# A change to a kernel

A Trainium2 kernel in raw Bass. Each change is traced through the code before it is run; then its result is given, and at the end why.

## The inputs

From the reference program:

~~~python
D_MODEL = 1024
BATCH = 1
SEQ = 512
DEPTH = 1
S5_GROUPS = 16
S5_GROUP_DIM = 16
S5_WIDTH = S5_GROUPS * S5_GROUP_DIM
S5_STATE = 64
S5_DT_MIN = 1e-3
S5_DT_MAX = 1e-1
MLSTM_HEADS = 4
MLSTM_HEAD_DIM = 96
MLSTM_WIDTH = MLSTM_HEADS * MLSTM_HEAD_DIM
MLSTM_CHUNK = 128
CONV_WIDTH = 4
FOX_HEADS = 6
FOX_HEAD_DIM = 64
FOX_WIDTH = FOX_HEADS * FOX_HEAD_DIM
FOX_BLOCK = 128
N_BRANCHES = 3
FFN_HIDDEN = -(-8 * D_MODEL // (3 * 256)) * 256
EPS = 1e-6
IN_SIZES = (S5_WIDTH,
            MLSTM_WIDTH,
            MLSTM_WIDTH,
            MLSTM_WIDTH,
            MLSTM_HEADS,
            MLSTM_HEADS,
            FOX_WIDTH,
            FOX_WIDTH,
            FOX_WIDTH,
            FOX_HEADS,
            N_BRANCHES * D_MODEL)
N_IN = S5_WIDTH + 3 * MLSTM_WIDTH + 2 * MLSTM_HEADS + 3 * FOX_WIDTH + FOX_HEADS + N_BRANCHES * D_MODEL
kernel_name = 'hybrid_s5_mlstm_fox_adaln'
~~~

The reference program's inputs, by name, type and shape:

~~~text
x: float32 [1, 512, 1024]
c: float32 [1, 1024]
mod_w: float32 [1, 1024, 6144]
mod_b: float32 [1, 6144]
norm1_g: float32 [1, 1024]
norm2_g: float32 [1, 1024]
w_in: float32 [1, 1024, 5646]
b_in: float32 [1, 5646]
s5_a_re: float32 [1, 16, 64]
s5_a_im: float32 [1, 16, 64]
s5_log_dt: float32 [1, 16]
s5_b_re: float32 [1, 16, 64, 16]
s5_b_im: float32 [1, 16, 64, 16]
s5_c_re: float32 [1, 16, 16, 64]
s5_c_im: float32 [1, 16, 16, 64]
s5_d: float32 [1, 256]
s5_w_glu: float32 [1, 256, 256]
mlstm_conv_w: float32 [1, 4, 384]
mlstm_conv_b: float32 [1, 384]
mlstm_wq: float32 [1, 4, 96, 96]
mlstm_wk: float32 [1, 4, 96, 96]
mlstm_norm_g: float32 [1, 384]
w_up_s5: float32 [1, 256, 1024]
w_up_mlstm: float32 [1, 384, 1024]
w_up_fox: float32 [1, 384, 1024]
w_out: float32 [1, 1024, 1024]
ffn_w1: float32 [1, 1024, 2816]
ffn_w3: float32 [1, 1024, 2816]
ffn_w2: float32 [1, 2816, 1024]
final_g: float32 [1024]
~~~

## The kernel

This version passes the check below. Parts that the changes do not touch are left out, as marked.

~~~python
import math
from contextlib import ExitStack
import concourse.bass as bass
from concourse import mybir
F32 = mybir.dt.float32
F32R = mybir.dt.float32r
I32 = mybir.dt.int32
ALU = mybir.AluOpType
ACT = mybir.ActivationFunctionType
AX = mybir.AxisListType
P = 128
D = 1024
KB = D // P
# ... lines 14 to 19 left out
NS5 = S5W // GD * NST // P
MH, MD = 4, 96
# ... lines 22 to 25 left out
MAGIC = 1.5 * 2.0 ** 23
TWO_PI = 2.0 * math.pi
C1 = 6.28125
C2 = 0.0019352436065673828
C3 = TWO_PI - C1 - C2
# ... lines 31 to 57 left out
def build(nc, x, c, mod_w, mod_b, norm1_g, norm2_g, w_in, b_in, a_re, a_im, log_dt, b_re, b_im,
# ... lines 59 to 61 left out
    with es:
# ... lines 63 to 66 left out
        def sem(name):
            return es.enter_context(nc.semaphore(name))
# ... lines 69 to 76 left out
        ident = sm("ident", [P])
# ... lines 78 to 85 left out
        sp = sm("sp", [26, NS5])
        spi = sm("spi", [NS5], I32)
        th_hi_r = sm("th_hi_r", [NS5], F32R)
# ... lines 89 to 93 left out
        epst = sm("epst", [1])
        halfpi = sm("halfpi", [1])
        warm = sm("warm", [1])
        sel = sm("sel", [10], F32R)
        warm2 = sm("warm2", [1])
# ... lines 99 to 107 left out
        assert small[0] <= 7, small[0]
# ... lines 109 to 117 left out
        tab_c = at("tab_c", [P, NS5, L], F32, 67)
        tab_s = at("tab_s", [P, NS5, L], F32, 83)
# ... lines 120 to 131 left out
        X = 131
# ... lines 133 to 138 left out
        tpos = at("tpos", [P, L], F32, X + 11.5)
        bT = at("bT", [P, 2, NS5, P], F32, X + 13.5)
# ... lines 141 to 146 left out
        Z = X + 29.5
# ... lines 148 to 160 left out
        negm = at("negm", [MH, L], F32, Z + 38.125)
        bsrc = at("bsrc", [P, 2, NS5, GD], F32, Z + 38.125)
        bbar = at("bbar", [P, 2, NS5 * GD], F32, Z + 39.125)
# ... lines 164 to 168 left out
        tmpp = at("tmpp", [P, L], F32, Z + 44.125)
        macc = at("macc", [P, 2, 256], F32, Z + 44.125)
        modrow = at("modrow", [1, 2, 512], F32, Z + 32.125)
        assert Z + 46.125 <= 207.5
# ... lines 173 to 183 left out
        mt = [at("mt0", [P, 3, L], F32, 115), at("mt1", [P, 3, L], F32, X)]
# ... lines 185 to 192 left out
        sil = at("sil", [P, 2, L], F32, 159)
        aa = at("aa", [P, 2, L], F32, 163)
# ... lines 195 to 201 left out
        assert 171 <= XT
        ps = [es.enter_context(nc.psum_tensor(f"bank{i}", [P, 512], F32)) for i in range(8)]
# ... lines 204 to 232 left out
        s_g2mm = sem("gate2_columns")
        s_modc = sem("mod_columns_ready")
        s_ssq = sem("x_square_sums")
        s_std = sem("std_ready")
        s_xn = sem("x_normalised")
        s_xt = sem("x_transposed")
        s_xnc = sem("x_transposed_copied")
        s_hhi = sem("h_hi_ready")
        s_hs = sem("h_in_float32")
        s_hlo = sem("h_lo_ready")
        s_evac = sem("w_in_chunk_out")
# ... lines 244 to 249 stand in the diff
        s_btc = sem("s5_b_copied")
        s_ct = sem("s5_c_transposed")
        s_ctc = sem("s5_c_placed")
        s_bu = sem("s5_bu_done")
        s_buc = sem("s5_bu_copied")
        s_pool = sem("s5_pool_products")
        s_scan = sem("s5_scans")
        s_state = sem("s5_states")
        s_ymm = sem("s5_y_accumulated")
        s_ypre = sem("s5_y_pre")
        s_gelu = sem("s5_gelu")
        s_glu = sem("s5_glu_product")
        s_glut = sem("s5_glu_tanh")
# ... lines 263 to 268 stand in the diff
        s_conv = sem("conv_ready")
        s_convt = sem("conv_tanh")
        s_cx = sem("conv_silu")
        s_vt = sem("v_transposed")
        s_vc = sem("v_copied")
        s_pad = sem("padding_zeroed")
        s_mqk = sem("mlstm_qk_product")
        s_mqkc = sem("mlstm_qk_copied")
        s_ms = sem("mlstm_scores")
        s_md = sem("mlstm_decay_arguments")
        s_me = sem("mlstm_decays")
# ... lines 280 to 302 left out
        s_x2t = sem("x_retransposed")
        s_x2c = sem("x_retransposed_copied")
        s_up = sem("w_up_gated")
        s_sum = sem("merged_sum")
        s_mhi = sem("merged_hi")
        s_mlo = sem("merged_lo")
        s_col = sem("columns_out")
        s_sq = sem("squares_ready")
        s_sqa = sem("squares_accumulated")
        s_sqmm = sem("squares_summed")
        s_dg = sem("rstd_diagonal")
# ... lines 314 to 320 stand in the diff
        s_sil = sem("silu_ready")
        s_ahi = sem("act_hi_ready")
        s_alo = sem("act_lo_ready")
        s_gf = sem("final_gain_loaded")
        s_fin = sem("x2_transposed")
        s_og = sem("out_gain_applied")
        s_oa = sem("out_first_half_ready")
        s_ot = sem("out_second_half_ready")
        s_out = sem("out_stored")
        block = es.enter_context(nc.Block())
        def win_cols(kind, i):
# ... lines 332 to 341 left out
        assert row == P
        SLOT_LOADS = {}
        count = [0, 0, 0, 0]
        for s in range(S_F1):
            count[s % 4] += 16 * (3 if s == 0 or S_UP <= s < S_OUT else 1)
            SLOT_LOADS[s] = count[s % 4]
        for s in range(S_F1, S_F2 + 24):
            SLOT_LOADS[s] = SLOT_LOADS[s - 4] + 16
        assert S_F1 % 4 == 1 and S_F2 % 4 == 1
        (DT, MAG, EM1, ANG, TH, KQ, SN, SH, CM1, PP, QQ, DEN, CR, CI, T1, T2, THP, TLO, POL,
         T3) = range(20)
# ... lines 353 to 358 stand in the diff
        H2_POOL = (2, 5)
        BT_BANK = (2, 3, 6, 1)
        FBANK = (0, 1, 2, 3, 7, 4, 5, 0)
        @block.sync
        def _(sp_):
            sp_.wait_ge(s_zero, 1)
            sp_.dma_start(rows2[96:104, :], row_view(c[0], 8)).then_inc(s_rows, 16)
            sp_.dma_start(rows2[0:8, :], a_re.rearrange("(i g) n -> i (g n)", g=2)).then_inc(s_rows, 16)
            sp_.dma_start(rows2[32:40, :], a_im.rearrange("(i g) n -> i (g n)", g=2)).then_inc(s_rows, 16)
            sp_.dma_start(ldt2[64:72, :], log_dt.rearrange("(i g) -> i g", g=2)).then_inc(s_rows, 16)
            for src, n, r in ROWS1[5:]:
# ... lines 370 to 405 left out
            for e in range(2 * KB):
# ... lines 407 to 420 left out
                for d in range(12):
# ... lines 422 to 425 left out
                    if d >= 3:
                        sp_.wait_ge(s_up, 12 if d < 7 else 3 * KB)
# ... lines 428 to 458 left out
        def _(pool):
            nc.gpsimd.memset(ident[:], 0.0).then_inc(s_const, 1)
# ... lines 461 to 463 left out
            nc.gpsimd.affine_select(out=ident[:], in_=ident[:], compare_op=ALU.not_equal, fill=1.0, base=0,
                                    pattern=[[-1, P]], channel_multiplier=1).then_inc(s_const, 1)
            nc.gpsimd.affine_select(out=negmask[:], in_=negmask[:], compare_op=ALU.is_ge, fill=NEG, base=0,
                                    pattern=[[-1, P]], channel_multiplier=1).then_inc(s_const, 1)
            nc.gpsimd.memset(raw[:, 0], 0.0).then_inc(s_pad, 1)
            nc.gpsimd.iota(tpos[:], pattern=[[1, L]], base=0, channel_multiplier=0,
                           allow_small_or_imprecise_dtypes=True).then_inc(s_const, 1)
            nc.gpsimd.memset(wqk[:], 0.0).then_inc(s_pad, 1)
            T, TS = nc.gpsimd.tensor_tensor, nc.gpsimd.tensor_scalar
            w0 = modA[:, 0]
            pool.wait_ge(s_mod0[0], 16)
            pool.wait_ge(s_cf, 1)
            T(w0, w0, bcast(cf[:], 512), ALU.mult).then_inc(s_modp, 1)
# ... lines 477 to 482 stand in the diff
            for i in range(NS5):
                s_, c_ = tab_s[:, i], tab_c[:, i]
                pool.wait_ge(s_buc, i + 1)
                pool.wait_ge(s_tab, 2 * (i + 1))
                if i:
                    pool.wait_ge(s_state, i)
                nc.gpsimd.tensor_tensor(pb[:, 0], s_, bu[:, 1], ALU.mult).then_inc(s_pool, 1)
                nc.gpsimd.tensor_tensor(pb[:, 1], s_, bu[:, 0], ALU.mult).then_inc(s_pool, 1)
                pool.wait_ge(s_scan, 2 * (i + 1))
                nc.gpsimd.tensor_tensor(pb[:, 0], s_, bu[:, 1], ALU.mult).then_inc(s_pool, 1)
                nc.gpsimd.tensor_tensor(pb[:, 1], s_, bu[:, 0], ALU.mult).then_inc(s_pool, 1)
            for h in range(MH):
                for j in range(NT):
                    pool.wait_ge(s_mp, NT * h + j + 1)
                    dst = pm[:, PJ[j]:PJ[j] + P]
                    nc.gpsimd.affine_select(out=dst, in_=dst, compare_op=ALU.is_ge, fill=0.0, base=0,
                                            pattern=[[1, P]], channel_multiplier=-1).then_inc(s_mk, 1)
            for e in range(2, 18):
                for d in range(12):
                    if MOD_AT[d] == e - 1:
                        pool.wait_ge(s_mprod, d + 1)
# ... lines 504 to 510 stand in the diff
                    pool.wait_ge(s_sum, 2 * n + 1)
                    T(mt[b][:, 0], mt[b][:, 0], mt[b][:, 2], ALU.add).then_inc(s_sum, 1)
                n = e - 11
                if n >= 1:
                    pool.wait_ge(s_sq, n + 1)
                    if n == 1:
                        T(sqa[:], sq[:, 0], sq[:, 1], ALU.add).then_inc(s_sqa, 1)
                    else:
                        pool.wait_ge(s_sqa, n - 1)
                        T(sqa[:], sqa[:], sq[:, n % 2], ALU.add).then_inc(s_sqa, 1)
            for k in H2_POOL:
                pool.wait_ge(s_hf, k + 1)
                T(h_lo[:, k], htm2[:, k % 4], h_hi[:, k].bitcast(F32), ALU.subtract).then_inc(s_hlop, 1)
            step2 = 0
            for blk, c0 in enumerate(range(0, D, 384)):
                n = min(384, D - c0)
                pool.wait_ge(s_h2, KB)
# ... lines 528 to 530 left out
                T(g2w[:, :, 0:n], g2w[:, :, 0:n], bcast(cf[:], n), ALU.mult).then_inc(s_g2, 1)
                for half in (4, 2, 1):
# ... lines 533 to 538 left out
                    T(dst, a, b, ALU.add).then_inc(s_g2, 1)
# ... lines 540 to 542 left out
            for n in range(1, KB - 1):
                pool.wait_ge(s_sq, KB + n + 1)
                if n == 1:
                    T(sqa2[:], sq2[:, 0], sq2[:, 1], ALU.add).then_inc(s_sqa, 1)
                else:
                    pool.wait_ge(s_sqa, KB - 3 + n)
                    T(sqa2[:], sqa2[:], sq2[:, n % 2], ALU.add).then_inc(s_sqa, 1)
        @block.scalar
        def _(act):
            steps = [0]
            def link(ins):
                steps[0] += 1
                ins.then_inc(act_step, 1)
                act.wait_ge(act_step, steps[0])
            A = nc.scalar.activation
            for src, n, r in ROWS1[:5]:
                act.dma_start(rows1[r:r + n, :], src).then_inc(s_rows1, 16)
            act.wait_ge(t_cols, 1)
            A(cf[:], s5c[:, 96:104], ACT.Silu).then_inc(s_cf, 1)
            act.wait_ge(s_x, 16)
            for t in range(NT):
                A(xnT[:, 2 * t:2 * t + 2, :].rearrange("p a b -> p (a b)"), xtok[:, t], ACT.Square,
                  accum_out=ssq[:, t:t + 1]).then_inc(s_ssq, 1)
            act.wait_ge(s_ssq, NT)
            act.wait_ge(s_zero, 4)
            A(rstd[:], ssq[:], ACT.Sqrt, bias=epst[:, 0:1], scale=1.0 / D).then_inc(s_std, 1)
            act.wait_ge(s_scal, 1)
# ... lines 570 to 576 stand in the diff
            def hi(s):
                act.wait_ge(w_loaded[s % 4], SLOT_LOADS[s])
                if s >= 3:
                    act.wait_ge(w_mm, s - 2)
                A(whi[:, s % 3], raw[:, s % 4], ACT.Copy).then_inc(w_hi, 1)
            def evac(s):
                kind, i = A_CHUNKS[s]
                src = ps[s % 2]
                act.wait_ge(w_mm, s + 1)
                if kind == "f":
                    act.wait_ge(s_small, 16 * 16)
                    A(fz[:], src[0:36, :], ACT.Identity, bias=fbias[0:36, 0:1]).then_inc(s_evac, 1)
# ... lines 589 to 608 left out
                else:
                    if i == 0:
                        act.wait_ge(s_state, NS5)
# ... lines 612 to 664 left out
            for t in range(1, S_F1):
# ... lines 666 to 671 left out
                if t < NS5:
# ... lines 673 to 699 left out
                for h in range(MH):
                    a = MQK_AT[h]
                    if t == a + 3:
# ... lines 703 to 705 left out
                        else:
                            act.wait_ge(s_bu, NS5)
# ... lines 708 to 714 left out
                for i in range(2):
                    if t == 33 + 2 * i:
                        act.wait_ge(s_glu, i + 1)
                        act.wait_ge(s_ymm, NS5)
                        A(pb[:, i], ps[(2, 7)[i]][:], ACT.Tanh, scale=0.5).then_inc(s_glut, 1)
                if t == 36:
                    act.wait_ge(s_mvar, 1)
                    A(mrms[:], mrms[:], ACT.Sqrt, bias=epst[:, 0:1], scale=1.0 / MD).then_inc(s_mstd, 1)
# ... lines 723 to 747 left out
                if 0 <= n < KB:
                    act.wait_ge(s_x2t, n + 1)
                    A(xT[:, n], ps[6][:], ACT.Copy).then_inc(s_x2c, 1)
                    for m in ([n - 1] if n else []) + ([n] if n == KB - 1 else []):
                        act.wait_ge(s_sum, 2 * (m + 1))
                        A(m_hi[:, m], mt[m % 2][:, 0], ACT.Copy, scale=0.5).then_inc(s_mhi, 1)
# ... lines 754 to 770 left out
            A(warm[:], epst[:], ACT.Sqrt)
# ... lines 772 to 779 left out
            A(rstd[:], ps[6][:, 0:NT], ACT.Sqrt, bias=epst[:, 0:1], scale=1.0 / D).then_inc(s_std, 1)
# ... lines 781 to 783 left out
                A(whi4[:, s % 4], raw[:, s % 4], ACT.Copy).then_inc(w_hi, 1)
            for k in range(KB):
                b = modc[:, 24 + k:25 + k]
                act.wait_ge(s_h2, k + 1)
                if k in H2_POOL:
                    A(htm2[:, k % 4], htmp[:, k % 4], ACT.Identity, bias=b)
                A(h_hi[:, k], htmp[:, k % 4], ACT.Identity, bias=b).then_inc(s_hf, 1)
            for s in range(S_F1 + 2, S_F1 + 4):
                act.wait_ge(w_loaded[s % 4], SLOT_LOADS[s])
                A(whi4[:, s % 4], raw[:, s % 4], ACT.Copy).then_inc(w_hi, 1)
            def silu_pair(i, u):
# ... lines 795 to 801 stand in the diff
                    silu_pair(i, u)
                    for w in range(2):
                        s = S_F1 + 4 + 2 * u + w
                        act.wait_ge(w_loaded[s % 4], SLOT_LOADS[s] + i * 16)
                        act.wait_ge(w_mm, i * 4 + (s - 3))
                        A(whi4[:, s % 4], raw[:, s % 4], ACT.Copy).then_inc(w_hi, 1)
            def hi_w2(q):
                s = S_F2 + q
                nk = W2K[q % 3]
                act.wait_ge(w_loaded[s % 4], SLOT_LOADS[s])
                act.wait_ge(w_mm, s - 3)
                A(whi4[:, s % 4, 0:nk], raw[:, s % 4, 0:nk], ACT.Copy).then_inc(w_hi, 1)
            def square2(n):
                act.wait_ge(s_col, KB + n + 1)
                if n >= 2:
                    act.wait_ge(s_sqa, KB - 2 + max(1, n - 2))
                A(sq2[:, n % 2], xT[:, n], ACT.Square).then_inc(s_sq, 1)
            for n in (NF - 2, NF - 1):
# ... lines 820 to 826 stand in the diff
                    hi_w2(1)
            for q in range(2, 24):
                hi_w2(q)
# ... lines 830 to 836 stand in the diff
            for t in range(NT):
                act.wait_ge(s_std, 4)
                act.wait_ge(s_og, t + 1)
                A(otok[:, t, 0:512], otok[:, t, 0:512], ACT.Copy, scale=rstd[:, t:t + 1]).then_inc(s_oa, 1)
        @block.vector
        def _(dve):
            V = nc.vector
            steps = [0]
            def link(ins):
                steps[0] += 1
                ins.then_inc(dve_step, 1)
                dve.wait_ge(dve_step, steps[0])
            V.memset(rows2[:], 0.0).then_inc(s_zero, 1)
            V.memset(fbias[:], 0.0).then_inc(s_zero, 1)
# ... lines 851 to 856 stand in the diff
            dve.wait_ge(t_rows, 1)
            V.tensor_copy(s5c[:], ps[4][:, 0:P]).then_inc(t_cols, 1)
            dve.wait_ge(t_cols, 1)
            def c_(n):
                return sp[:, n]
            are, aim, ldt = s5c[:, 0:8], s5c[:, 32:40], s5c[:, 64:72]
            def tt(o, a, b, op):
                link(V.tensor_tensor(o, a, b, op))
            def ts(o, a, s1, s2, op0, op1=None):
                link(V.tensor_scalar(o, a, s1, s2, op0, op1) if op1 is not None
                     else V.tensor_scalar(o, a, s1, None, op0))
            def stt(o, a, s1, b, op0, op1):
                link(V.scalar_tensor_tensor(out=o, in0=a, scalar=s1, in1=b, op0=op0, op1=op1))
            def exact_exp(o, om1, src):
                ln2_hi, ln2_lo = 0.693359375, math.log(2.0) - 0.693359375
                ts(c_(T1), src, -200.0, 200.0, ALU.max, ALU.min)
                ts(c_(KQ), c_(T1), 1.0 / math.log(2.0), MAGIC, ALU.mult, ALU.add)
                ts(c_(KQ), c_(KQ), MAGIC, None, ALU.subtract)
                stt(c_(T1), c_(KQ), -ln2_hi, c_(T1), ALU.mult, ALU.add)
                stt(c_(T1), c_(KQ), -ln2_lo, c_(T1), ALU.mult, ALU.add)
                ts(c_(POL), c_(T1), 1.0 / math.factorial(8), None, ALU.mult)
                for n in range(7, 0, -1):
                    stt(c_(POL), c_(POL), 1.0 / math.factorial(n), c_(T1), ALU.add, ALU.mult)
                ts(c_(KQ), c_(KQ), 127.0, None, ALU.add)
                ts(spi[:], c_(KQ), 0.0, 255.0, ALU.max, ALU.min)
                ts(spi[:], spi[:], 23, None, ALU.logical_shift_left)
# ... lines 883 to 890 left out
            tt(c_(ANG), c_(DT), aim, ALU.mult)
            ts(c_(KQ), c_(ANG), 1.0 / TWO_PI, MAGIC, ALU.mult, ALU.add)
            ts(c_(KQ), c_(KQ), MAGIC, None, ALU.subtract)
            for part in (C1, C2, C3):
                stt(c_(ANG), c_(KQ), -part, c_(ANG), ALU.mult, ALU.add)
            V.tensor_scalar(c_(TH), c_(ANG), -3.1415925, 3.1415925, ALU.max, ALU.min).then_inc(s_scal, 1)
            dve.wait_ge(s_scal, 1)
            ts(c_(THP), c_(TH), 1.0 / TWO_PI, None, ALU.mult)
            link(V.tensor_copy(th_hi_r[:], c_(THP)))
            f_hi = th_hi_r[:].bitcast(F32)
            ts(c_(TLO), f_hi, -C1, None, ALU.mult)
# ... lines 902 to 908 stand in the diff
                ts(r, r, MAGIC, None, ALU.subtract)
                stt(r, tpos[:], f_hi[:, i:i + 1], r, ALU.mult, ALU.subtract)
                stt(r, tpos[:], sp[:, TLO, i:i + 1], r, ALU.mult, ALU.add)
                V.tensor_scalar(r, r, -0.5, 0.5, ALU.max, ALU.min).then_inc(s_ang, 1)
            dve.wait_ge(s_const, 6)
            angles(0)
            dve.wait_ge(s_std, 1)
            link(V.reciprocal(rstd[:], rstd[:]))
            for t in range(NT):
                V.tensor_scalar(xtok[:, t], xtok[:, t], rstd[:, t:t + 1], None, ALU.mult).then_inc(s_xn, 1)
            dve.wait_ge(t_rows, 2)
# ... lines 920 to 929 left out
            ts(c_(CM1), c_(T1), -2.0, None, ALU.mult)
# ... lines 931 to 943 left out
            tt(c_(CI), c_(T1), c_(T2), ALU.subtract)
# ... lines 945 to 948 left out
            def spread(t, q, ut, half):
                b0 = (q * NS5 + 4 * ut) * P
# ... lines 951 to 953 left out
            for q in range(2):
                tt(b3[0], bsrc[:, q], cr, ALU.mult)
                tt(b3[1], bsrc[:, 1 - q], ci, ALU.mult)
                for ut in range(2):
                    for half in range(2):
                        rows = slice(64 * half, 64 * half + 64)
                        V.tensor_tensor(spread(bpad, q, ut, half), b3[0][rows, 4 * ut:4 * ut + 4],
                                        b3[1][rows, 4 * ut:4 * ut + 4],
                                        ALU.add if q else ALU.subtract).then_inc(s_bpad, 1)
# ... lines 963 to 981 left out
            ts(w2m[:, 0], w2m[:, 0], cf[:, 0:1], None, ALU.mult)
# ... lines 983 to 992 left out
            def lo(s):
                dve.wait_ge(w_hi, s + 1)
                V.tensor_tensor(wlo[:, s % 4], raw[:, s % 4], whi[:, s % 3].bitcast(F32),
                                ALU.subtract).then_inc(w_lo, 1)
# ... lines 997 to 1005 left out
            for k in range(KB):
# ... lines 1007 to 1014 left out
                V.tensor_tensor(h_lo[:, k], hs[:, k % 2], h_hi[:, k].bitcast(F32), ALU.subtract).then_inc(s_hlo, 1)
            lo(2)
            def s5_first(i):
# ... lines 1018 to 1022 left out
                link(V.tensor_tensor(pr, tab_c[:, i], bu[:, 0], ALU.mult))
                link(V.tensor_tensor(pi, tab_c[:, i], bu[:, 1], ALU.mult))
# ... lines 1025 to 1027 left out
                link(V.tensor_tensor(pi, pi, pb[:, 1], ALU.subtract))
                decay = sp[:, MAG, i:i + 1].broadcast_to([P, L])
                V.tensor_tensor_scan(bu[:, 0], decay, pr, 0.0, ALU.mult, ALU.add).then_inc(s_scan, 1)
                V.tensor_tensor_scan(bu[:, 1], decay, pi, 0.0, ALU.mult, ALU.add).then_inc(s_scan, 1)
            def s5_second(i):
                pr, pi = pa[:, i % 2, 0], pa[:, i % 2, 1]
                dve.wait_ge(s_scan, 2 * (i + 1))
                link(V.tensor_tensor(pr, tab_c[:, i], bu[:, 0], ALU.mult))
                link(V.tensor_tensor(pi, tab_c[:, i], bu[:, 1], ALU.mult))
                dve.wait_ge(s_pool, 4 * i + 3)
                link(V.tensor_tensor(pr, pr, pb[:, 0], ALU.subtract))
                dve.wait_ge(s_pool, 4 * i + 4)
                V.tensor_tensor(pi, pi, pb[:, 1], ALU.add).then_inc(s_state, 1)
            def forget_rows():
                link(V.memset(rt[:], 0.0))
                dve.wait_ge(s_ln, 1)
                link(V.scalar_tensor_tensor(out=lf[:], in0=fz[0:10, :], scalar=0.0, in1=lf[:],
                                            op0=ALU.min, op1=ALU.subtract))
                link(V.tensor_tensor_scan(fcum[:], ones[0:10, 0:1].broadcast_to([10, L]), lf[:], 0.0,
                                          ALU.mult, ALU.add))
                link(V.tensor_copy(rt[0:MH, :], fz[32:36, :]))
                link(V.tensor_tensor(rt[0:MH, :], rt[0:MH, :], fcum[0:MH, :], ALU.subtract))
# ... lines 1050 to 1062 stand in the diff
                    return vec[:, V_CW + 3 * tap + i:V_CW + 3 * tap + i + 1]
                link(V.tensor_scalar(cx[:, i], mqk[:, i], wc(3), vec[:, V_CB + i:V_CB + i + 1],
                                     ALU.mult, ALU.add))
                for back in range(1, 4):
                    ins = V.scalar_tensor_tensor(out=cx[:, i, back:L], in0=mqk[:, i, 0:L - back],
                                                 scalar=wc(3 - back), in1=cx[:, i, back:L],
                                                 op0=ALU.mult, op1=ALU.add)
                    if back < 3:
                        link(ins)
                    else:
                        ins.then_inc(s_conv, 1)
            m_bank = {0: (3, 0), 1: (4, 0), 3: (4, 384), 2: (7, 0)}
# ... lines 1075 to 1114 left out
            def nft_row(t):
                if t >= 2:
                    dve.wait_ge(s_fs, FH * (t - 1))
                ln = P * (t + 1)
                if t == 0:
                    dve.wait_ge(s_ms, NT * MH)
                    link(V.tensor_scalar(nft[:], ones[0:42, 0:2].unsqueeze(2).broadcast_to([42, 2, L]), 0.0, None,
                                         ALU.mult))
                else:
                    dve.wait_ge(s_nft, t)
                v, n_hi = tmpp[0:10, 0:ln], nft[0:10, t % 2, 0:ln]
                link(V.tensor_scalar(v, fcum[:, 0:ln], fcum[:, P * t:P * t + 1], -1.0, ALU.subtract, ALU.mult))
                link(V.tensor_copy(n_hi, v))
                V.tensor_tensor(nft[32:42, t % 2, 0:ln], v, n_hi.bitcast(F32), ALU.subtract).then_inc(s_nft, 1)
# ... lines 1129 to 1137 left out
            def fox_out(t):
                dve.wait_ge(s_fe, FH * (t + 1))
                link(V.reciprocal(rinv[:, FH * t:FH * t + FH], rsum[:, FH * t:FH * t + FH]))
                dve.wait_ge(s_fv, FH * (t + 1))
                if t:
                    dve.wait_ge(s_fot, t)
                else:
                    dve.wait_ge(s_nft, NT)
                V.tensor_tensor(fo[:].rearrange("p (h n) -> p h n", n=FD),
                                ps[6][:, 0:FW].rearrange("p (h n) -> p h n", n=FD),
                                bcast(rinv[:, FH * t:FH * t + FH], FD), ALU.mult).then_inc(s_fo, 1)
            def fox_out_copy(t):
                dve.wait_ge(s_fot, t + 1)
                V.tensor_copy(fox[:, :, t * P:(t + 1) * P],
                              ps[5][:, 0:FW].rearrange("p (i n) -> p i n", n=P)).then_inc(s_foc, 1)
            def fox_lo(t):
                dve.wait_ge(s_yhi, 5 + t + 1)
                sl = slice(t * P, (t + 1) * P)
                V.tensor_tensor(yf_lo[:, :, sl], fox[:, :, sl], yf_hi[:, :, sl].bitcast(F32),
                                ALU.subtract).then_inc(s_ylo, 1)
            def merge_lo(n):
                dve.wait_ge(s_mhi, n + 1)
                V.scalar_tensor_tensor(out=m_lo[:, n], in0=mt[n % 2][:, 0], scalar=0.5,
                                       in1=m_hi[:, n].bitcast(F32), op0=ALU.mult,
                                       op1=ALU.subtract).then_inc(s_mlo, 1)
            def residual(n, bank, g0):
# ... lines 1164 to 1175 stand in the diff
                if t - 3 in S5_AT:
                    s5_first(S5_AT.index(t - 3))
                if t - 4 in S5_AT:
                    s5_second(S5_AT.index(t - 4))
                if t in (9, 11, 13):
                    conv((t - 9) // 2)
                if t in (10, 12, 14):
                    i = (t - 10) // 2
                    dve.wait_ge(s_convt, i + 1)
                    V.scalar_tensor_tensor(out=cx[:, i], in0=ctmp[:], scalar=1.0, in1=cx[:, i],
                                           op0=ALU.add, op1=ALU.mult).then_inc(s_cx, 1)
# ... lines 1187 to 1207 left out
                if t == 38:
                    for i in range(2):
                        dve.wait_ge(s_yhi, i + 1)
                        V.scalar_tensor_tensor(out=ys_lo[:, i], in0=y5[:, i], scalar=0.5,
                                               in1=ys_hi[:, i].bitcast(F32), op0=ALU.mult,
                                               op1=ALU.subtract).then_inc(s_ylo, 1)
                if t == 39:
                    m_out(0)
                    m_out(1)
                if t == 41:
                    m_out(2)
                if t == 42:
                    for i in range(3):
                        dve.wait_ge(s_yhi, 2 + i + 1)
                        V.scalar_tensor_tensor(out=ym_lo[:, i], in0=hm[:, i], scalar=ngh[:, i:i + 1],
                                               in1=ym_hi[:, i].bitcast(F32), op0=ALU.mult,
                                               op1=ALU.subtract).then_inc(s_ylo, 1)
                if t in (32, 34, 36, 39):
                    nft_row({32: 0, 34: 1, 36: 2, 39: 3}[t])
                p = t - FOX_AT - 3
# ... lines 1228 to 1237 stand in the diff
                    fox_out_copy(3)
                    for tt_ in range(NT):
                        fox_lo(tt_)
                n = t - S_UP - 3
                if 0 <= n < KB:
                    if n:
                        merge_lo(n - 1)
                    if n >= 2:
                        dve.wait_ge(s_mhi, n - 1)
                    dve.wait_ge(w_mm, S_UP + n + 1)
                    banks = ((0, 1, 2), (3, 4, 7))[n % 2]
                    for b in range(3):
                        V.scalar_tensor_tensor(out=mt[n % 2][:, b], in0=gates[:, 8 * b + n], scalar=1.0,
# ... lines 1251 to 1256 stand in the diff
                    V.tensor_tensor(modc[:, 16:24], ps[5][:, 0:8], vec[:, V_MOD + 16:V_MOD + 24],
                                    ALU.add).then_inc(s_modc, 1)
                if t == S_UP + MOD_AT[7] + 3:
                    dve.wait_ge(s_modmm, 8)
                    link(V.tensor_tensor(modc[:, 32:40], ps[7][:, 0:8], vec[:, V_MOD + 32:V_MOD + 40], ALU.add))
                    V.scalar_tensor_tensor(out=gs2[:], in0=modc[:, 32:40], scalar=1.0, in1=vec[:, V_N2:V_N2 + 8],
                                           op0=ALU.add, op1=ALU.mult).then_inc(s_gs2, 1)
                n = t - S_OUT - 3
                if 0 <= n < KB:
                    if n == 0:
                        dve.wait_ge(s_modc, 3)
# ... lines 1268 to 1283 left out
            def h2_lo(k):
                dve.wait_ge(s_hf, k + 1)
                V.scalar_tensor_tensor(out=h_lo[:, k], in0=htmp[:, k % 4], scalar=modc[:, 24 + k:25 + k],
                                       in1=h_hi[:, k].bitcast(F32), op0=ALU.add, op1=ALU.subtract
                                       ).then_inc(s_hlo, 1)
            def lo4(s):
                dve.wait_ge(w_hi, s + 1)
                V.tensor_tensor(wlo[:, s % 4], raw[:, s % 4], whi4[:, s % 4].bitcast(F32),
                                ALU.subtract).then_inc(w_lo, 1)
            dve.wait_ge(s_std, 2)
            link(V.reciprocal(rstd[:], rstd[:]))
            V.tensor_tensor(dg[:], ident[:].unsqueeze(1).broadcast_to([P, NT, P]), bcast(rstd[:], P),
# ... lines 1296 to 1298 left out
            for k in range(KB):
                dve.wait_ge(s_x1g, k + 1)
                if k >= 4:
                    dve.wait_ge(s_hf, k - 3)
                    dve.wait_ge(s_hlo, KB + k - 3 - sum(j <= k - 4 for j in H2_POOL))
                V.tensor_tensor(htmp[:, k % 4], x1g[:, k], ps[2][:], ALU.mult).then_inc(s_h2, 1)
                if k and k - 1 not in H2_POOL:
                    h2_lo(k - 1)
            h2_lo(KB - 1)
            lo4(S_F1 + 1)
            lo4(S_F1 + 2)
            lo4(S_F1 + 3)
# ... lines 1311 to 1318 stand in the diff
                for u in range(2):
                    n = i * 2 + u
                    act_product(n, u, lambda a: a[:, bass.ds(n, 1), :].rearrange("p a b -> p (a b)"))
                    for w in range(2):
                        s = S_F1 + 4 + 2 * u + w
                        dve.wait_ge(w_hi, i * 4 + (s + 1))
                        V.tensor_tensor(wlo[:, s % 4], raw[:, s % 4], whi4[:, s % 4].bitcast(F32),
                                        ALU.subtract).then_inc(w_lo, 1)
            def lo_w2(q):
                s = S_F2 + q
                nk = W2K[q % 3]
                dve.wait_ge(w_hi, s + 1)
                V.tensor_tensor(wlo[:, s % 4, 0:nk], raw[:, s % 4, 0:nk], whi4[:, s % 4, 0:nk].bitcast(F32),
                                ALU.subtract).then_inc(w_lo, 1)
# ... lines 1333 to 1360 left out
        def _(pe):
# ... lines 1362 to 1370 left out
            tr(ps[4][:, 0:P], rows2[:], ident[:]).then_inc(t_rows, 1)
            pe.wait_ge(s_rows1, 16 * len(ROWS1))
            tr(ps[5][:, 0:P], rows1[:], ident[:]).then_inc(t_rows, 1)
            pe.wait_ge(s_xn, NT)
            for k in range(KB):
                if k >= 4:
                    pe.wait_ge(s_xnc, k - 3)
                for t in range(NT):
                    ins = tr(ps[k % 4][:, t * P:(t + 1) * P], xtok[:, t, k * P:(k + 1) * P], ident[:])
# ... lines 1380 to 1395 left out
            def b_transposes(g):
# ... lines 1397 to 1399 left out
                for j in range(4):
                    b0 = (q * NS5 + 4 * ut + j) * P
                    ins = tr(ps[BT_BANK[g]][:, j * P:(j + 1) * P], bpad[:, b0:b0 + P], ident[:])
# ... lines 1403 to 1411 left out
            for q in range(2):
                for ut in range(2):
                    c0 = (2 * q + ut) * P
                    ins = tr(ps[4][:, c0:c0 + P], cdup[:, q, ut].rearrange("p a b -> p (a b)"), ident[:])
# ... lines 1416 to 1429 left out
            def s5_y(i):
# ... lines 1431 to 1436 left out
                for q in range(2):
                    b0 = (q * NS5 + i) * P
# ... lines 1439 to 1441 left out
            def v_transposes(v):
# ... lines 1443 to 1448 left out
                for t in range(NT):
                    ins = tr(ps[6][:, t * P:(t + 1) * P], vtmp[:, v % 2, t * P:(t + 1) * P], ident[:])
# ... lines 1451 to 1457 left out
                    pe.wait_ge(s_mh, h - 1)
                parts = [(e, part[1]) for e, part in enumerate(HEAD_PARTS) if part[0] == h]
                for q, bank in enumerate((2, 5)):
                    for n, (e, tile) in enumerate(parts):
                        ins = mm(ps[bank][0:MD, :], wqk[:, 6 * q + e, :], cx[:, tile], start=(n == 0),
                                 stop=(n == len(parts) - 1))
                ins.then_inc(s_mqk, 1)
            def m_scores(h):
                if h:
                    pe.wait_ge(s_md, NT * h)
                else:
# ... lines 1469 to 1474 stand in the diff
                    pe.wait_ge(s_mp, NT * h)
                for j in range(NT):
                    b, c0 = {0: (3, 0), 1: (4, 0), 3: (4, 384), 2: (7, 0)}[j]
                    mm(ps[b][:, c0:c0 + L - P * j], kr[:, h % 2, j * P:(j + 1) * P], qr[:, h % 2, j * P:L],
                       start=True, stop=True).then_inc(s_ms, 1)
            def m_numerators(h):
                pe.wait_ge(s_mk, NT * (h + 1))
                pe.wait_ge(s_pad, 3)
                if h < MH - 1:
                    pe.wait_ge(s_mqkc, 2 * (h + 2))
                for t in range(NT):
# ... lines 1486 to 1500 left out
            def m_transposes(i):
# ... lines 1502 to 1505 left out
                for t in range(NT):
                    ins = tr(ps[(2, 7, 2)[i]][:, t * P:(t + 1) * P], hall[:, t, i * P:(i + 1) * P], ident[:])
                ins.then_inc(s_mt, 1)
            def fox_scores(n):
# ... lines 1510 to 1518 left out
                mm(b, sel[0:42, MH + h:MH + h + 1].broadcast_to([42, P]), nft[:, t % 2, 0:ln],
# ... lines 1520 to 1522 left out
            def fox_transposes(n, outs):
# ... lines 1524 to 1531 left out
                for j in range(t + 1):
                    ins = tr(ps[5][:, j * P:(j + 1) * P], pf[:, n % 2, j * P:(j + 1) * P], ident[:])
# ... lines 1534 to 1543 left out
            def fox_out_transposes(t, copied):
# ... lines 1545 to 1548 left out
                for i in range(3):
                    ins = tr(ps[5][:, i * P:(i + 1) * P], fo[:, i * P:(i + 1) * P], ident[:])
# ... lines 1551 to 1557 left out
            def jobs(t):
                if t == 5:
                    pe.wait_ge(s_rt, 1)
                    pe.wait_ge(s_ctc, 8)
                    for i in range(NT):
                        ins = tr(ps[6][:, i * 36:(i + 1) * 36], rt[:, i * P:(i + 1) * P], ident[0:36, 0:36])
# ... lines 1564 to 1624 left out
            for n in range(KB):
# ... lines 1626 to 1633 left out
                else:
                    pe.wait_ge(s_up, 3 * (n - 1))
# ... lines 1636 to 1650 left out
                for t in range(NT):
                    ins = tr(ps[6][:, t * P:(t + 1) * P], xtok2[:, t, n * P:(n + 1) * P], ident[:])
# ... lines 1653 to 1660 left out
            for n in range(KB):
                s = S_OUT + n
                pe.wait_ge(w_lo, s + 1)
                pe.wait_ge(*((s_up, 3 * (KB - 1)) if n < 2 else (s_col, n - 1)))
# ... lines 1665 to 1670 left out
                if n == 0:
                    pe.wait_ge(s_up, 3 * KB)
                late_mod(KB + n)
            pe.wait_ge(s_x2c, KB)
            pe.wait_ge(s_sqa, KB - 2)
            pe.wait_ge(s_sq, KB)
            sum_squares(sqa, sq[:, (KB - 1) % 2], 0)
            pe.wait_ge(s_dg, 1)
            mm(ps[2][:], ones[:], dg[:].rearrange("p t n -> p (t n)"), start=True, stop=True).then_inc(s_rb, 1)
            with pe.Fori(0, NF // 2) as i:
                for u in range(2):
                    for w in range(2):
# ... lines 1683 to 1689 stand in the diff
                                    pe.wait_ge(s_hlop, H2_POOL.index(k) + 1)
                                else:
                                    pe.wait_ge(s_hlo, KB + k + 1 - sum(j < k for j in H2_POOL))
                            ins = split_mm(ps[2 * u + w][:], whi4[:, s % 4, k], wlo[:, s % 4, k], h_hi[:, k],
                                           h_lo[:, k], k == 0, k == KB - 1)
                        ins.then_inc(w_mm, 1)
            pe.wait_ge(s_g2, 12)
            for m in range(KB):
                ins = mm(ps[7][:, 16 + m:17 + m], g2a[:, m * P:(m + 1) * P], ones[:, 0:1], start=True, stop=True)
            ins.then_inc(s_g2mm, 1)
            with pe.Fori(0, 2) as i:
# ... lines 1701 to 1713 left out
            for g in range(2 * NT):
# ... lines 1715 to 1724 left out
                for i in range(4):
                    ins = tr(ps[FBANK[g]][:, i * P:(i + 1) * P], xT[:, 4 * half + i, t * P:(t + 1) * P], ident[:])
# ... lines 1727 to 1747 left out
~~~

## The check

Each version is built for the chip and then run in the instruction-level simulator with its race detector on. The run must end, and the outputs must be finite and agree with the reference within bounds. A version can fail by a data race, a semaphore race, a deadlock, NaN or inf, wrong values, a read of memory that it has not written, or a refusal by the build. The simulator fills memory that was never written with NaN and refuses most reads of bytes that still belong to an earlier tile. The race detector takes semaphore waits and drains, with what follows from them, as order. Queue order serves between TensorE's matmuls and transposes, except in the row-tile case below; on another engine it does not order a compute instruction's write after an earlier compute instruction's read, whatever the distance. It also counts as data races, when nothing orders them, two engines on one PSUM bank and 32-partition quadrant, reads included; two matmuls from different row tiles of one tiling mode into one bank and quadrant; and two Pool instructions in which different Q7 cores both read or both write the same 16 partitions, the cores being counted from each operand's start partition. A wait on an engine's compute instruction covers its earlier compute instructions. Most reads of SBUF or PSUM bytes last written under another tensor's name are refused, padding included.

## Change 1, to the kernel above

~~~diff
--- before.py
+++ after.py
@@ -244,6 +244,7 @@
         s_scal = sem("s5_scalar_inputs")
         s_trig = sem("s5_trig")
         s_ang = sem("s5_angles")
+        s_angp = sem("s5_angle_steps_pool")
         s_tab = sem("s5_tables")
         s_bpad = sem("s5_b_placed")
         s_bt = sem("s5_b_transposed")
@@ -263,6 +264,7 @@
         s_y5 = sem("s5_y_ready")
         s_ln = sem("log_sigmoid_parts")
         s_rt = sem("token_rows_ready")
+        s_rows_m = sem("m_rows_in_parts")
         s_rtt = sem("token_rows_transposed")
         s_gt = sem("token_columns_ready")
         s_emt = sem("exp_minus_m")
@@ -314,7 +316,8 @@
         s_gs2 = sem("scale2_ready")
         s_x1g = sem("x1_scaled")
         s_rb = sem("rstd_broadcast")
-        s_h2 = sem("x1_and_act_products")
+        s_h2 = sem("x1_over_rms")
+        s_act = sem("act_products")
         s_hf = sem("h2_hi_ready")
         s_hlop = sem("h2_lo_ready_pool")
         s_halfb = sem("scaled_biases_ready")
@@ -353,6 +356,8 @@
         S5_AT = [3 + 2 * i for i in range(NS5)]
         MQK_AT = [18 + 3 * h for h in range(MH)]
         FOX_AT = 31
+        TAB0 = 4
+        ANG_STEPS = 7
         MOD_AT = (3, 4, 5, 7, 8, 9, 10, 11, 11, 12, 12, 13)
         MOD_SLOT = (0, 1, 2, 3, 4, 5, 2, 6, 7, 8, 3, 4)
         MOD_COL = (2048, 2304, 2560, 2816, 4096, 4352, 4608, 4864, 3072, 3328, 3584, 3840)
@@ -477,6 +482,22 @@
             for n, half in enumerate((4, 2, 1)):
                 pool.wait_ge(s_modp, n + 1)
                 T(w0[:, 0:half], w0[:, 0:half], w0[:, half:2 * half], ALU.add).then_inc(s_modp, 1)
+            pool.wait_ge(s_scal, 2)
+            step = 0
+            for i in range(TAB0, NS5):
+                r, u = tab_c[:, i], tmpp[:]
+                for ins in (lambda: TS(r, tpos[:], sp[:, THP, i:i + 1], MAGIC, ALU.mult, ALU.add),
+                            lambda: TS(r, r, MAGIC, None, ALU.subtract),
+                            lambda: TS(u, tpos[:], th_hi_r[:, i:i + 1].bitcast(F32), None, ALU.mult),
+                            lambda: T(r, u, r, ALU.subtract),
+                            lambda: TS(u, tpos[:], sp[:, TLO, i:i + 1], None, ALU.mult),
+                            lambda: T(r, r, u, ALU.add),
+                            lambda: TS(r, r, -0.5, 0.5, ALU.max, ALU.min)):
+                    if step:
+                        pool.wait_ge(s_angp, step)
+                    ins().then_inc(s_angp, 1)
+                    step += 1
+            assert step == ANG_STEPS * (NS5 - TAB0)
             pool.wait_ge(s_mod1, 4)
             nc.gpsimd.memset(vm[:, :, :, MD], 1.0).then_inc(s_pad, 1)
             nc.gpsimd.memset(qpad[:], 0.0).then_inc(s_pad, 1)
@@ -504,7 +525,7 @@
                         w = modr[MOD_SLOT[d]]
                         T(w[:, 0:4], w[:, 0:4], w[:, 4:8], ALU.add).then_inc(s_mhalf, 1)
                 n = e - 3
-                if 0 <= n < KB:
+                if 0 <= n < KB - 1:
                     pool.wait_ge(s_up, 3 * (n + 1))
                     b = n % 2
                     T(mt[b][:, 0], mt[b][:, 0], mt[b][:, 1], ALU.add).then_inc(s_sum, 1)
@@ -570,7 +591,10 @@
             A(sp[:, SN], sp[:, TH], ACT.Sin).then_inc(s_trig, 1)
             A(sp[:, SH], sp[:, TH], ACT.Sin, scale=0.5).then_inc(s_trig, 1)
             def table(i):
-                act.wait_ge(s_ang, i + 1)
+                if i < TAB0:
+                    act.wait_ge(s_ang, i + 1)
+                else:
+                    act.wait_ge(s_angp, ANG_STEPS * (i - TAB0 + 1))
                 A(tab_s[:, i], tab_c[:, i], ACT.Sin, scale=TURN).then_inc(s_tab, 1)
                 link(A(tab_c[:, i], tab_c[:, i], ACT.Abs))
                 A(tab_c[:, i], tab_c[:, i], ACT.Sin, bias=halfpi[:, 0:1], scale=-TURN).then_inc(s_tab, 1)
@@ -795,7 +819,7 @@
                 n = i * 2 + u
                 act.wait_ge(w_mm, n * 2 + (S_F1 + 1))
                 A(sil[:, u], ps[2 * u][:], ACT.Silu).then_inc(s_sil, 1)
-                act.wait_ge(s_h2, n + (KB + 1))
+                act.wait_ge(s_act, n + 3)
                 A(a_hi[:, bass.ds(n, 1), :].rearrange("p a b -> p (a b)"), aa[:, u], ACT.Copy).then_inc(s_ahi, 1)
             with act.Fori(0, NF // 2 - 1) as i:
                 for u in range(2):
@@ -820,7 +844,7 @@
                 u = n % 2
                 act.wait_ge(w_mm, n * 2 + S_F1 + 1)
                 A(sil[:, u], ps[2 * u][:], ACT.Silu).then_inc(s_sil, 1)
-                act.wait_ge(s_h2, n + (KB + 1))
+                act.wait_ge(s_act, n + 3)
                 A(a_hi[:, n], aa[:, u], ACT.Copy).then_inc(s_ahi, 1)
                 if u == 0:
                     hi_w2(0)
@@ -830,7 +854,7 @@
                 if q % 3 == 0 and q >= 6:
                     square2(q // 3 - 2)
             square2(KB - 2)
-            A(warm2[:], epst[:], ACT.Sqrt)
+            A(warm[:], epst[:], ACT.Sqrt)
             square2(KB - 1)
             act.wait_ge(s_sqmm, 2)
             A(rstd[:], ps[6][:, 8:8 + NT], ACT.Sqrt, bias=epst[:, 0:1], scale=1.0 / D).then_inc(s_std, 1)
@@ -851,6 +875,7 @@
             V.memset(epst[:], EPS).then_inc(s_zero, 1)
             V.memset(halfpi[:], math.pi / 2).then_inc(s_zero, 1)
             V.memset(bpad[:, 0:2048], 0.0).then_inc(s_zero, 1)
+            V.memset(warm2[:], 0.0).then_inc(s_act, 2)
             dve.wait_ge(s_rows, 16 * 4)
             V.tensor_copy(rows2[64:72, :].rearrange("i (g n) -> i g n", g=2),
                           bcast(ldt2[64:72, :], NST)).then_inc(s_ldt, 1)
@@ -902,7 +927,8 @@
             tt(c_(TLO), c_(TLO), c_(TH), ALU.add)
             for part in (C2, C3):
                 stt(c_(TLO), f_hi, -part, c_(TLO), ALU.mult, ALU.add)
-            ts(c_(TLO), c_(TLO), 1.0 / TWO_PI, None, ALU.mult)
+            V.tensor_scalar(c_(TLO), c_(TLO), 1.0 / TWO_PI, None, ALU.mult).then_inc(s_scal, 1)
+            dve.wait_ge(s_scal, 2)
             def angles(i):
                 r = tab_c[:, i]
                 ts(r, tpos[:], sp[:, THP, i:i + 1], MAGIC, ALU.mult, ALU.add)
@@ -1050,13 +1076,15 @@
                 link(V.tensor_tensor_scan(negm[:], rt[0:MH, :], rt[0:MH, :], 0.0, ALU.max, ALU.max))
                 link(V.tensor_tensor(rt[32:36, :], negm[:], fcum[0:MH, :], ALU.add))
                 link(V.tensor_scalar(rt[32:36, :], rt[32:36, :], -1.0, None, ALU.mult))
-                link(V.tensor_scalar(negm[:], negm[:], -1.0, None, ALU.mult))
+                V.tensor_scalar(negm[:], negm[:], -1.0, None, ALU.mult).then_inc(s_rt, 1)
+            def m_rows():
+                dve.wait_ge(s_rt, 1)
                 link(V.tensor_scalar(negr[:], ones[0:36, 0:1].broadcast_to([36, L]), 0.0, None, ALU.mult))
                 link(V.tensor_copy(negr[0:MH, :], negm[:]))
                 link(V.tensor_tensor(negr[32:36, :], negm[:], negr[0:MH, :].bitcast(F32), ALU.subtract))
                 link(V.tensor_scalar(sel[0:42, :], ones[0:42, 0:1].broadcast_to([42, 10]), 0.0, None, ALU.mult))
                 link(V.tensor_copy(sel[0:10, :], ident[0:10, 0:10]))
-                V.tensor_copy(sel[32:42, :], ident[32:42, 32:42]).then_inc(s_rt, 1)
+                V.tensor_copy(sel[32:42, :], ident[32:42, 32:42]).then_inc(s_rows_m, 1)
             def conv(i):
                 dve.wait_ge(s_evac, A_CHUNKS.index(("mqk", i)) + 1)
                 def wc(tap):
@@ -1164,12 +1192,18 @@
                 V.scalar_tensor_tensor(out=xT[:, n], in0=ps[bank][:], scalar=modc[:, g0 + n:g0 + n + 1],
                                        in1=xT[:, n], op0=ALU.mult, op1=ALU.add).then_inc(s_col, 1)
             for t in range(1, S_F1):
+                if t in (39, 42, 45):
+                    fox_out((t - 39) // 3)
+                if t in (41, 44):
+                    fox_out_copy((t - 41) // 3)
                 if t >= 3:
                     lo(t)
-                if t < NS5:
+                if t < TAB0:
                     angles(t)
                 if t == 5:
                     forget_rows()
+                if t == 21:
+                    m_rows()
                 if t == 8:
                     dve.wait_ge(s_rtt, 1)
                     V.tensor_copy(gt[:].rearrange("p t n -> p (t n)"), ps[6][:, 0:NT * 36]).then_inc(s_gt, 1)
@@ -1228,10 +1262,6 @@
                 if 0 <= p < 12:
                     fox_max(2 * p)
                     fox_max(2 * p + 1)
-                if t in (39, 42, 45):
-                    fox_out((t - 39) // 3)
-                if t in (41, 44):
-                    fox_out_copy((t - 41) // 3)
                 if t == NA + 2:
                     fox_out_copy(2)
                     fox_out(3)
@@ -1251,6 +1281,10 @@
                                                in1=ps[banks[b]][:], op0=ALU.add, op1=ALU.mult
                                                ).then_inc(s_up, 1)
                     if n == KB - 1:
+                        m0 = mt[n % 2]
+                        for b in (1, 2):
+                            dve.wait_ge(*((s_up, 3 * KB) if b == 1 else (s_sum, 2 * n + 1)))
+                            V.tensor_tensor(m0[:, 0], m0[:, 0], m0[:, b], ALU.add).then_inc(s_sum, 1)
                         merge_lo(n)
                 if t == S_OUT + 3:
                     dve.wait_ge(s_modmm, 4)
@@ -1311,8 +1345,8 @@
             def act_product(n, u, dst):
                 dve.wait_ge(s_sil, n + 1)
                 dve.wait_ge(w_mm, n * 2 + (S_F1 + 2))
-                V.tensor_tensor(aa[:, u], sil[:, u], ps[2 * u + 1][:], ALU.mult).then_inc(s_h2, 1)
-                dve.wait_ge(s_h2, n + (KB + 1))
+                V.tensor_tensor(aa[:, u], sil[:, u], ps[2 * u + 1][:], ALU.mult).then_inc(s_act, 1)
+                dve.wait_ge(s_act, n + 3)
                 dve.wait_ge(s_ahi, n + 1)
                 V.tensor_tensor(dst(a_lo), aa[:, u], dst(a_hi).bitcast(F32), ALU.subtract).then_inc(s_alo, 1)
             with dve.Fori(0, NF // 2 - 1) as i:
@@ -1469,6 +1503,7 @@
                     pe.wait_ge(s_vc, 6)
                     pe.wait_ge(s_ypre, 2)
                     pe.wait_ge(s_buc, NS5)
+                    pe.wait_ge(s_rows_m, 1)
                 mm(ps[6][:], sel[0:36, h:h + 1].broadcast_to([36, P]), negr[:], start=True, stop=True)
                 pe.wait_ge(s_mqkc, 2 * (h + 1))
                 if h:
@@ -1683,7 +1718,9 @@
                         s = S_F1 + 2 * u + w
                         pe.wait_ge(w_lo, i * 4 + (s + 1))
                         if w == 0:
-                            pe.wait_ge(s_h2, i * 2 + (KB - 1 + u))
+                            pe.wait_ge(s_act, i * 2 + (1 + u))
+                            if u == 1:
+                                pe.wait_ge(s_h2, KB)
                         for k in range(KB):
                             if u == 0 and w == 0:
                                 if k in H2_POOL:
~~~

### Trace

1. The hunks in order.
- New semaphores s_angp, s_rows_m, s_act; constants TAB0 = 4, ANG_STEPS = 7.
- Pool gains the angles of tables 4 to 7, using tab_c, tmpp, tpos, sp and th_hi_r.
- Pool's merged sum stops at n = 6; DVE does n = 7 on mt[1] and increments s_sum.
- ACT table(i) waits on s_angp from i = 4.
- Both silu waits become `s_act, n + 3`, and the late warm-up writes warm instead of warm2.
- DVE memsets warm2 with `then_inc(s_act, 2)`.
- s_scal gets a second increment, after TLO.
- forget_rows is cut in two; m_rows runs at t = 21, and PE m_scores(0) waits for s_rows_m.
- fox_out and fox_out_copy move to the top of DVE's loop body.
- act_product increments s_act; PE's gated loop waits on s_act, and for u = 1 on s_h2.

2. Pool angles: are the inputs ready? `pool.wait_ge(s_scal, 2)` follows DVE's TLO write. THP and th_hi_r are earlier DVE writes that the same wait covers. tpos is Pool's own iota, and Pool's waits on s_modp, incremented by later Pool instructions, cover it. All operands are SBUF and fp32, so GpSimd's lack of a PSUM port does not matter. Step numbers run from 0 to 27, and `pool.wait_ge(s_angp, step)` joins each step to the one before. For i = 4, table waits for 7; for i = 7 it waits for 28, and the assert agrees with 7*4.

3. Is tmpp free while Pool uses it as scratch? u is written in steps 2 and 4 of each table before it is read, under its own name. Its printed users are nft_row, from t = 32, and the alias macc, whose uses are left out. The s5 loop's `pool.wait_ge(s_tab, 2 * (i + 1))` and DVE's scans come after the tables. The unseen macc and early layout lines stay undecided. Numerically, the product of tpos with th_hi_r is stored before the subtraction; the high part was rounded to float32r, so this looks harmless.

4. Does the s_sum handover race? Pool brings s_sum to 14 with n = 6. At n = 7 DVE first runs merge_lo(6), which waits for s_mhi 7; ACT's m_hi[6] waited for s_sum 14. DVE's increments 15 and 16 therefore follow Pool's. The first add waits for `s_up, 3 * KB`, the second for s_sum 15, and ACT's m = 7 copy waits for 16. The count is ordered.

5. s_act offset: the memset gives 2, and product n brings it to n + 3. ACT and DVE wait for n + 3, which is right. PE for i, u needs product 2i + u - 2, thus a count of 2i + u + 1, which is the wait written. At i = 0, u = 0 the value 1 is met at once, so are banks 0 and 1 free? PE passed `pe.wait_ge(s_sq, KB)` earlier, which follows the residuals. At u = 1 bank 2 was read by the htmp products, and `pe.wait_ge(s_h2, KB)` covers all eight. Every increment of s_act comes from DVE. An increment of 2 on a compute instruction departs from the usual 1 that the Trainium skill names in its key constraints, but nothing printed refuses it.

6. m_rows: PE at t = 5 needs rt alone. s_rt is now incremented by the negm negation, issued after the linked rt writes, so rt is covered. negm is read again at t = 21; bsrc and bbar share its bytes, and their printed uses precede the loop. PE m_scores(0) needs negr and sel and waits for s_rows_m. Of its other waits, s_mqkc is met by ACT around t = 21, s_vc, s_ypre and s_buc stood there before the change, and m_rows itself waits only for s_rt, so this piece adds no cycle. Later sel readers on PE sit behind m_scores(0).

7. Writing warm twice: ACT's two writes are separated by waits on PE and DVE work that depends on ACT instructions issued after the first one. That orders them.

8. The fox_out move. Body order at t = 39 is now: fox_out(0), lo(39), ..., m_out(0), m_out(1), then `if t in (32, 34, 36, 39): nft_row(...)`, then fox_max. What does fox_out(0) wait for? First s_fe 6, then s_fv 6, then, because t is 0, the `else` branch: `dve.wait_ge(s_nft, NT)`.

9. Who supplies s_nft? Only the last line of nft_row prints an increment, `.then_inc(s_nft, 1)`, one per call. Calls run at t = 32, 34, 36 and 39, giving 1, 2, 3, 4. NT is 4 (512 tokens in blocks of 128; the calls also run from 0 to 3). nft_row(t) itself waits for s_nft at t, which fits exactly one increment per row. So when DVE reaches the top of t = 39 the semaphore holds 3.

10. Could the fourth increment come first? nft_row(3) is on the same DVE stream, in the same iteration, after the moved call. A wait blocks everything behind it on that engine, and no printed line of another engine increments s_nft. In the old order the call stood after nft_row(3) and fox_max, so the count of 4 was already issued when the wait came. Now DVE waits at 4 with 3 available, for an instruction that it cannot reach. lo(39) is also stuck, so w_lo stops and PE's later chunks starve.

11. Remaining moved calls. fox_out(1) at t = 42 waits for s_fot 1, and fox_out_copy(0) at t = 41 also waits for s_fot 1; their PE lines are partly left out, so their timing cannot be settled. Both lie after the stall. fox_out_copy(2), fox_out(3) and fox_out_copy(3) did not move.

12. Forecast: steps 8 to 10 give a stall on every schedule, since one engine's stream waits on its own later increment. It needs no race and no numerical accident. The only open points, macc and early aliases in step 3, are possible at most and rest on unseen lines. The run is expected to stop in the simulator with DVE at fox_out(0), s_nft at 3 against 4.

Verdict before the run: it deadlocks (chance of passing: 3 in 100).

### Result

The version deadlocked.

~~~text
DeadlockException: Deadlock detected!
simulate(): machine quiescent with 29 timeline(s) still parked — deadlock:
  core 0 I-1333: parked on SemWait { wait: SyncWait { sync_type: semaphore, id: 196, ant_name: Some("fox_row_max"), wait_mode: sem_ge_imm, wait_value: Some(11), wait_reg: None }, receive_overhead_ns: 4 }
  core 0 I-2734: parked on SemWait { wait: SyncWait { sync_type: semaphore, id: 194, ant_name: Some("fox_forget_rows"), wait_mode: sem_ge_imm, wait_value: Some(4), wait_reg: None }, receive_overhead_ns: 7 }
  core 0 I-302: parked on SemWait { wait: SyncWait { sync_type: semaphore, id: 119, ant_name: Some("w_chunk_multiplied"), wait_mode: sem_ge_imm, wait_value: Some(38), wait_reg: None }, receive_overhead_ns: 0 }
  core 0 I-4663: parked on SemWait { wait: SyncWait { sync_type: semaphore, id: 201, ant_name: Some("fox_normalised"), wait_mode: sem_ge_imm, wait_value: Some(1), wait_reg: None }, receive_overhead_ns: 29 }
  core 0 I-723: parked on SemWait { wait: SyncWait { sync_type: semaphore, id: 213, ant_name: Some("w_up_gated"), wait_mode: sem_ge_imm, wait_value: Some(3), wait_reg: None }, receive_overhead_ns: 35 }
[cut]
~~~

## Trying a fix

Trace steps 8 to 10 found this fault: I-2734 is parked on fox_forget_rows for 4, the wait of fox_out(0) on s_nft, with nft_row(3) behind it. A repair must restore only that order; fox_out(0) after fox_max disturbs no other printed call.

~~~diff
--- before.py
+++ after.py
@@ -1193,5 +1193,5 @@
                                        in1=xT[:, n], op0=ALU.mult, op1=ALU.add).then_inc(s_col, 1)
             for t in range(1, S_F1):
-                if t in (39, 42, 45):
+                if t in (42, 45):
                     fox_out((t - 39) // 3)
                 if t in (41, 44):
@@ -1263,4 +1263,6 @@
                     fox_max(2 * p)
                     fox_max(2 * p + 1)
+                if t == 39:
+                    fox_out(0)
                 if t == NA + 2:
                     fox_out_copy(2)
~~~

nft_row(3) now brings s_nft to 4 before fox_out(0) waits, and the parked fox_normalised wait for 1 is then served. The other calls stay early. The stalled fox_out(0) had already passed its s_fe and s_fv waits at the top of t = 39, so the same spacing likely serves t = 42 and 45. Left-out PE lines, or a race in the later gated loop that the stall hid, remain the risk, a moderate one. Chance of passing: 82 in 100.

The patched version passed the check.

The pass confirms that with fox_out(0) behind nft_row(3) the wait is met, and that the four calls left at the top find their counts in the simulator; the patched version was not run on a chip. The patch cures the fault and adds no wait. It gives up one of the five moved calls, fox_out(0). The other place to mend is nft_row(3), which might go above fox_out(0); that rests on left-out lines, since nft_row(3) also waits for `s_fs` and m_out's lines are not printed. The spacing argument for t = 42 and 45 rested partly on left-out lines.

## Why change 1 failed

The rule is in the code: a wait holds its engine's later instructions, so no engine may wait for an increment that only it issues later. In the passing kernel the fox_out block stood after nft_row and fox_max in the t = 39 pass, so the count was already issued.

A chip would hang too: the Trainium skill's PSUM page calls VectorE's queue strict FIFO, and its hang page names unsatisfiable waits as a cause. Not run there.

The trace in hindsight. Steps 8 to 10 decided it, and they hold. The message confirms the wait for 4; the count of 3 comes from the code.

Steps 3, 6 and 11 rested on left-out lines: macc's users, ACT's work around t = 21, and PE's fox transposes. The failing run settles that step 6 adds no stall: DVE got past nft_row(0), which waits for `dve.wait_ge(s_ms, NT * MH)`, so m_scores(0) had passed its waits. It does not settle the other two. Step 12 called the points of step 3 the only open ones, although step 11 had left the timing of the other fox calls open too. The patched version's pass settles them for the simulator only, since that version keeps the Pool angles, m_rows, the s_act offset and the four other moved calls.

To carry over. When a block holding a wait is moved earlier within one engine's loop body, count the increments that the same engine has issued by that point, at the trip where the wait's special branch is taken. If the count needs a producer call that is left below the new place, the wait is unsatisfiable.
